# A change to a kernel

A Trainium2 kernel in raw Bass. Each change is traced through the code before it is run; then its result is given, and at the end why.

## The inputs

From the reference program:

~~~python
D_MODEL = 2048
BATCH = 1
SEQ = 256
DEPTH = 1
D_MIX = D_MODEL
D_RWKV = D_MIX // 2
RWKV_HEAD = 64
RWKV_HEADS = D_RWKV // RWKV_HEAD
D_POOL = D_MIX - D_RWKV
POOL_WINDOWS = (2, 4, 8, 16)
N_POOL_GROUPS = len(POOL_WINDOWS)
POOL_GROUP = D_POOL // N_POOL_GROUPS
DECAY_LORA = max(32, int(round(1.8 * D_RWKV ** 0.5 / 32)) * 32)
AAA_LORA = max(32, int(round(1.8 * D_RWKV ** 0.5 / 32)) * 32)
GATE_LORA = max(32, int(round(0.6 * D_RWKV ** 0.8 / 32)) * 32)
RWKV_SPLITS = (D_RWKV, 2 * D_RWKV, 3 * D_RWKV, 3 * D_RWKV + DECAY_LORA, 3 * D_RWKV + DECAY_LORA + AAA_LORA)
N_RWKV_COLS = 3 * D_RWKV + DECAY_LORA + AAA_LORA + GATE_LORA
D_IN = N_RWKV_COLS + D_POOL
D_FF = ((8 * D_MODEL // 3 + 255) // 256) * 256
CONV_WIDTH = 3
N_MOD = 6
RMS_EPS = 1e-6
GN_EPS = 64e-5
L2_EPS = 1e-12
ROPE_THETA = 500000.0
NORM_EPS = 1e-6
BLOCK = 128
MAX_POS_OFFSET = 1024
MLA_HEADS = D_MODEL // 128
MLA_NOPE = 128
MLA_ROPE = 64
MLA_V = 128
MLA_QK = MLA_NOPE + MLA_ROPE
def setup_inputs(seed=0):
    out = dict(first_inputs(seed))
    for name, value in second_inputs(seed + 1).items():
        if name != "x":
            out[name + "_2"] = value
    return out
def setup_inputs(seed=0):
    import zlib
    import numpy as np
    out = dict(_drawn_inputs(seed))
    spreads = {}
    factors = {'b_ada': 3.097,
     'w2': 2.704,
     'a0': 4.572,
     'ln_x_w': 4.393,
     'ln_x_b': 8.0,
     'pool_b': 8.0,
     'conv_b': 8.0,
     'g_pre_2': 4.044,
     'g_post_2': 5.399,
     'g_kv_2': 8.0}
    for name, (base, spread) in spreads.items():
        noise = np.random.default_rng([zlib.crc32(name.encode()), seed]).standard_normal(out[name].shape)
        drawn = base * np.exp(spread * noise) if base else spread * noise
        out[name] = jnp.asarray(drawn.astype(out[name].dtype))
    for name, factor in factors.items():
        out[name] = (out[name] * factor).astype(out[name].dtype)
    return out
~~~

## The kernel

This version passes the check below. Parts that the changes do not touch are left out, as marked.

~~~python
from contextlib import ExitStack
import concourse.bass as bass
from concourse import mybir
F32 = mybir.dt.float32
F32R = mybir.dt.float32r
I32 = mybir.dt.int32
ACT = mybir.ActivationFunctionType
ALU = mybir.AluOpType
AX = mybir.AxisListType
P = 128
T = 256
D = 2048
DT = D // P
RT = 8
CH = 64
DECAY = 0.6065306597126334
KB = 1024
BASE = 16512
C_ONES, C_ID, C_BLK, C_MU, C_LOW, C_LOWT, C_INVC = 0, 128, 256, 384, 640, 1408, 2176
# ... lines 20 to 25 stand in the diff
                  ("k_k", 8), ("k_a", 8), ("r_k", 8), ("ln_w", 8), ("ln_b", 8), ("pool_b", 8), ("pool_s", 8),
                  ("norm2_g", 16), ("conv", 88 * 3), ("conv_b", 88), ("norm_f", 16), ("g_pre", 16),
                  ("g_post", 16), ("g_kv", 4), ("freq", 4)):
    PAR[_name] = (sum(n for _, n in PAR.values()), _n)
N_PAR = sum(n for _, n in PAR.values())
class Book:
    def __init__(self):
        self.n = {}
    def up(self, name, k=1):
        self.n[name] = self.n.get(name, 0) + k
        return self.n[name]
    def at(self, name):
        return self.n.get(name, 0)
SLOTS = 4
UNIT, SLOT_OF, SLOT_BEFORE, WIDE, LANDED = {}, [], [], [], []
def lay_units():
    keys = [("in", q, c) for q in range(4) for c in range(3)] + [("rkv", k) for k in range(24)]
    first = len(keys)
    keys += [("w_out", k) for k in range(16)]
    for i in range(12):
        up = [("up", i, k) for k in range(8)] if i < 11 else []
# ... lines 47 to 52 left out
    for n, key in enumerate(keys):
        if n < 12:
            slot = (0, 1, 4, 5)[n % 4]
        else:
            slot = (n - 9 if n < first else n - first) % SLOTS
        UNIT[key] = n
        SLOT_OF.append(slot)
        SLOT_BEFORE.append(last.get(slot))
        WIDE.append(4 * (416, 512, 384)[key[2]] if key[0] == "in" else {("kv", 4): 1024}.get(key, 2048))
        landed[slot] += 32 if key[-1] == "qr" else 16
        LANDED.append(landed[slot])
        last[slot] = n
    return first, len(keys)
# ... lines 66 to 76 left out
DIL_AT = {key: p for p, key in enumerate(DILATED)}
SCORES_AT = {DIL_AT["dil", i, 6]: i for i in range(8)}
TURNED_AT = {p + 2: i for p, i in SCORES_AT.items()}
MIXED_AT = {p + 3: i for p, i in SCORES_AT.items()}
# ... lines 81 to 96 left out
def halves_behind(i):
    ups = {0: (2, 4, 5, 6, 7), 1: (1, 3, 5, 7), 10: (1, 3, 5, 6, 7)}.get(i, (1, 2, 3, 5, 6, 7) if i < 5 else (1, 3, 5, 6, 7))
    return ups, (0, 1, 2, 3) if 0 < i < 10 else (0, 1, 2) if i == 11 else ()
def quarter_loads():
    order, halves = [], []
    for i in range(12):
        ups, downs = halves_behind(i)
        for n in range(8 if i < 11 else 0):
            order.append(("up", i, n))
# ... lines 106 to 109 left out
    behind = {}
    for k in range(2, len(halves) // 2):
        behind.setdefault(order[halves[2 * k - 3] + 4], []).append(k)
    return behind
# ... lines 114 to 117 left out
def program(nc, xT_in, consts, att_consts, params, pos, w_ada, w_in, w2, a2, g2, pool_w, w_out, w_up, w_down,
            w_ada2, w_in2, w_kvb, w_mla, w_dil, w_o, out):
    ctx = ExitStack()
    with ctx:
        ctx.enter_context(nc.sbuf_tensor("arena", [P, (229344 - 16512) // 4 - 8], F32))
        def at(name, kb, shape, dt=F32):
            return nc.alloc_sbuf_tensor_at(name, shape, dt, offset=BASE + int(kb * KB))
# ... lines 125 to 134 left out
        AD = [at(f"ada{k}", 16 + 8 * k, [P, 2048]) for k in range(4)]
# ... lines 136 to 138 left out
        mod = at("mod", 92.5, [P, 9 * DT])
        cact = at("cact", 93.25, [P, 32])
        small = at("small", 93.5, [P, 64])
# ... lines 142 to 175 left out
        rk = [at(f"rk{b}", W0 + place, [P, 4, T]) for b, place in enumerate((16, 96))]
# ... lines 177 to 186 left out
        TOK = {w: at(f"{w}tok", W0 + 4 * k, [P, RT, P]) for k, w in enumerate("BKV")}
        Z = at("Z", W0 + 100, [P, 2, RT, CH])
# ... lines 189 to 197 left out
        sqx = [at(f"sqx{b}", W0 + place, [P, 4, T]) for b, place in enumerate((88, 72))]
        sqy = [at(f"sqy{b}", W0 + place, [P, 4, T]) for b, place in enumerate((92, 76))]
# ... lines 200 to 204 left out
        HH = [at(f"hid_high{b}", W0 + place, [P, 4, T], F32R) for b, place in enumerate((32, 88))]
        HL = [at(f"hid_low{b}", W0 + place, [P, 4, T], F32R) for b, place in enumerate((36, 92))]
        dacc = at("dacc", W0 + 40, [P, 2, D])
        rawu = [at(f"rawu{b}", W0 + 56 + 1.125 * b, [P, T + 2]) for b in range(4)]
        cva = [at(f"cva{b}", W0 + 61 + b, [P, T]) for b in range(4)]
        sil = at("sil", W0 + 66, [P, T])
        hfu = at("hfu", W0 + 67, [P, T])
# ... lines 212 to 217 stand in the diff
        CB = [at(f"c_wide{k}", W0 + place, [P, DT, 32]) for k, place in enumerate((107.75, 107))]
        ROW = [at(f"mod_row{k}", W0 + place, [P, 512]) for k, place in enumerate((109.75, 109))]
        acc2 = [at(f"acc2{b}", W0 + place, [P, 512]) for b, place in enumerate((106, 108, 104))]
        BH = at("mix_high", W0 + 32, [P, 8, T], F32R)
        BL = at("mix_low", W0 + 40, [P, 8, T], F32R)
        Y = at("Y", W0 + 48, [P, DT, T])
        CKH = at("ckv_high", W0 + 64, [P, 4, T], F32R)
        CKL = at("ckv_low", W0 + 68, [P, 4, T], F32R)
        sgl = [at(f"sgl{b}", W0 + place, [P, 2, T]) for b, place in enumerate((86, 88, 106))]
        sgz = [at(f"sgz{b}", W0 + place, [P, 2, T]) for b, place in enumerate((64, 66, 106))]
# ... lines 228 to 256 left out
        bank = [ctx.enter_context(nc.psum_tensor(f"bank{b}", [P, 512], F32)) for b in range(8)]
# ... lines 258 to 273 left out
        f_landed = sems("f_landed", 2)
        f_free = sem("f_free")
# ... lines 276 to 281 left out
        ada_sums = sem("ada_sums")
# ... lines 283 to 288 left out
        ada_free = sem("ada_free")
# ... lines 290 to 315 left out
        gates_ready = sem("gates_ready")
        y_ready = sem("y_ready")
# ... lines 318 to 326 stand in the diff
        def mod_col(t):
            return 4 * (t // 2) + DT * (t % 2) if t < 8 else 4 * t
# ... lines 329 to 331 left out
        def use(*key):
            use_of[key] = len(uses)
            uses.append(key)
        for tt in range(2):
# ... lines 336 to 346 left out
            for n in LEVELS[1:]:
                for hb in range(2):
                    use(tt, "T1", n, hb)
                for hb in range(2):
                    if n != LEVELS[-1]:
# ... lines 352 to 358 left out
            for c in range(2):
                for hb in range(2):
                    use(tt, "Z", c, hb)
# ... lines 362 to 365 left out
                use(tt, "Y", c)
# ... lines 367 to 371 left out
        @block.sync
        def _(sp):
# ... lines 374 to 385 left out
            def ada_rows(w, first, quarters=range(4)):
                for s in quarters:
                    if B.at("ada") >= 4:
                        sp.wait_ge(a_free, B.at("ada") - 3)
                    dst = AD[s][:, :].rearrange("p (j n) -> p j n", j=4)
                    src = w[512 * s:512 * s + 512, first:first + 512]
                    sp.dma_start(dst, src.rearrange("(j p) n -> p j n", p=P)).then_inc(a_landed[s], 16)
                    B.up("ada")
            def ada_quarter(w, first, q):
                k = B.up("adf") - 1
                if k >= 2:
                    sp.wait_ge(f_free, k - 1)
                dst = AF[k % 2][:, :].rearrange("p (j n) -> p j n", j=4)
                src = w[512 * q:512 * q + 512, first:first + 512]
                sp.dma_start(dst, src.rearrange("(j p) n -> p j n", p=P)).then_inc(f_landed[k % 2], 16)
            def first_turns(n):
                for _ in range(n):
                    k = B.up("adf") - 1
                    if k >= 2:
                        sp.wait_ge(f_free, k - 1)
                    t, eighth = divmod(k, 8)
                    block, turn = FIRST_TURNS[t]
                    src = (w_ada, w_ada2)[block][256 * eighth:256 * eighth + 256, 512 * turn:512 * turn + 512]
                    sp.dma_start(AE[k % 2][:, :].rearrange("p (j n) -> p j n", j=2),
                                 src.rearrange("(j p) n -> p j n", p=P)).then_inc(f_landed[k % 2], 16)
# ... lines 411 to 413 left out
            for t in range(8):
                if t % 2 == 0:
                    ada_rows(w_ada, P * mod_col(t))
# ... lines 417 to 421 left out
                else:
                    ada_rows(w_ada, P * mod_col(t), (0,))
                    in_rows(t // 2, 1)
                    ada_rows(w_ada, P * mod_col(t), (1,))
                    in_rows(t // 2, 2)
                    ada_rows(w_ada, P * mod_col(t), (2, 3))
# ... lines 428 to 436 left out
            for k in range(2, 24):
                load(("rkv", k), cols_of(w_in, P * k))
                if k == 5:
                    sp.wait_ge(gate_pe, 2)
                    sp.wait_ge(zp_ready, 8)
                    first_turns(2)
# ... lines 443 to 450 stand in the diff
            sp.wait_ge(gate_sp, 1)
            for k in range(2):
                load(("w_out", k), cols_of(w_out, P * k))
            ada_rows(w_ada, 2 * D + 512 * (N_EARLY - 9), (2, 3))
            sp.wait_ge(a_free, 4 * N_EARLY - 2)
            load(("w_out", 2), cols_of(w_out, 2 * P))
            sp.wait_ge(a_free, 4 * N_EARLY)
# ... lines 458 to 462 left out
            def ups(i, ks):
                for k in ks:
# ... lines 465 to 468 left out
            def quarter(i, q):
                w, first = (w_ada, 5 * D + 512 * i) if i < 4 else (w_ada2, 512 * (i - 4))
                ada_quarter(w, first, q)
            def behind(*key):
                for k in QUARTERS.get(key, ()):
# ... lines 474 to 478 left out
            for k in range(4, 8):
                ups(0, (k,))
                behind("up", 0, k)
            for i in range(1, 11):
                for k in range(8):
                    ups(i, (k,))
                    behind("up", i, k)
                for s in range(4):
                    downs(i - 1, (s,))
                    behind("down", i - 1, s)
# ... lines 489 to 492 left out
            def gate_rows(n):
                for _ in range(n):
                    k = B.up("gate") - 1
                    t, j = divmod(k, DT)
                    if k >= 2:
                        sp.wait_ge(g_free, k - 1)
                    c = 2 * D + 512 * t
                    sp.dma_start(AG[k % 2][:, :], w_ada2[P * j:P * j + P, c:c + 512]).then_inc(g_landed[k % 2], 16)
            for key in ATTENTION + [("gl", k) for k in range(2, 16)]:
# ... lines 502 to 504 left out
                if key[0] == "proj":
                    _, half, k = key
# ... lines 507 to 510 left out
                _, half, i, w = key
# ... lines 512 to 514 left out
                elif w == "qr":
# ... lines 516 to 523 left out
                elif w[0] == "q":
# ... lines 525 to 527 left out
                if half or i:
                    gate_rows({"kvb": 2, "q0": 1, "q1": 1, "z0": 2, "z1": 2}.get(w, 0))
            for key in DILATED:
                if key[0] == "dv":
                    _, half, g, q = key
                    c = 5696 + 2 * 3072 + 1024 * g + 512 * half
                    load(key, w_in2[512 * q:512 * q + 512, c:c + 512], kt=4, cols=512)
                elif key[0] == "dil":
                    _, i, n = key
                    c = 14912 if n == 6 else 5696 + (1, 0)[n % 2] * 3072 + n // 2 * 1024
                    load(key, cols_of(w_in2, i * P + c))
                elif key[0] == "glz":
# ... lines 540 to 551 left out
        @block.gpsimd
        def _(pool):
            for k, credit in enumerate(bank_free + list(x_free.values()) + [ada_free]):
# ... lines 555 to 559 left out
            def summed(o, src, n, first=0):
                for j in range(n):
                    pool.wait_ge(sq_done, B.up("sq_done"))
                    if j == 1:
                        after(pool.tensor_tensor(o[:, :], src[:, first, :], src[:, first + 1, :], ALU.add))
                    elif j:
                        after(pool.tensor_tensor(o[:, :], o[:, :], src[:, first + j, :], ALU.add))
            pool.wait_ge(act_to_dve, 1)
            for k in range(8):
# ... lines 569 to 579 left out
                after(pool.tensor_scalar(ztmp[:, :], cur[:, 16:272], 1.0 / win, None, ALU.mult))
                after(pool.tensor_tensor(ztmp[:, 0:16], cur[:, 16:32], cc(C_INVC + 16 * (k // 2), 16), ALU.mult))
# ... lines 582 to 588 stand in the diff
                        w = AE[k % 2][:, 512 * j:512 * j + 512]
                        col = cact[:, DT * block + 2 * eighth + j:DT * block + 2 * eighth + j + 1]
                        if eighth == j == 0:
                            ins = pool.tensor_scalar(acc_e[:, :], w, col, None, ALU.mult)
                        else:
                            after(pool.tensor_scalar(prod_e[:, :], w, col, None, ALU.mult))
                            ins = pool.tensor_tensor(acc_e[:, :], prod_e[:, :], acc_e[:, :], ALU.add)
# ... lines 596 to 598 left out
                    ins.then_inc(f_free, 1)
                    pool.wait_ge(f_free, k)
                pool.memset(small[:, 56:57], 0.0).then_inc(ada_sums, 1)
# ... lines 602 to 629 left out
            for turn in range(N_LATE):
                acc = acc_g[turn % 2]
                if turn >= 2:
                    pool.wait_ge(ada_full, N_EARLY + 1 + N_FFN + turn - 1)
                for j in range(DT):
                    k = DT * turn + j
                    pool.wait_ge(g_landed[k % 2], 16 * (k // 2 + 1))
                    o = acc if j == 0 else prod_g[:, :].rearrange("p (a b) -> p a b", a=2)
                    pool.tensor_scalar(o, AG[k % 2][:, :].rearrange("p (a b) -> p a b", a=2), cact[:, DT + j:DT + j + 1], None,
                                       ALU.mult).then_inc(g_free, 1)
                    pool.wait_ge(g_free, k + 1)
                    if j:
                        after(pool.tensor_tensor(acc, o, acc, ALU.add))
                pool.memset(small[:, 56:57], 0.0).then_inc(ada_sums, 1)
# ... lines 644 to 649 left out
        @block.tensor
        def _(pe):
# ... lines 652 to 658 left out
            def ada(*accs, n=4):
                pe.wait_ge(ada_sums, B.up("ada_sums", len(accs)))
                pe.wait_ge(ada_free, B.up("ada_free"))
                for k, acc in enumerate(accs):
                    for m in range(n):
                        part = acc[:, m * P:m * P + P] if len(acc.shape) == 2 else acc[:, m // 2, m % 2 * P:m % 2 * P + P]
                        mm = pe.matmul(bank[6][:, n * k + m:n * k + m + 1], part, cc(C_ONES, 1), start=True, stop=True)
                mm.then_inc(ada_full, 1)
            def mod_piece():
                t, q = divmod(B.up("piece") - 1, 5)
                if q == 4:
                    pe.wait_ge(row_done, t + 1)
                    for m in range(4):
                        mm = pe.matmul(bank[6][:, m:m + 1], ROW[home(t)][:, m * P:m * P + P], small[:, 39:40],
                                       start=True, stop=True)
                    mm.then_inc(ada_full, 1)
                    return
                if q == 0:
                    pe.wait_ge(ada_free, B.up("ada_free"))
                pe.wait_ge(a_landed[q], 16 * (t + 1))
                for j in range(4):
                    mm = pe.matmul(bank[6][32 * j:32 * j + 32, :], CB[home(t)][:, 4 * q + j, :],
                                   AD[q][:, 512 * j:512 * j + 512], start=q == 0, stop=q == 3, skip_group_check=True)
                mm.then_inc(a_free, 1)
# ... lines 683 to 686 left out
            def three(o, wh, wl, ah, al, first, last):
                pe.matmul(o, wh, ah, start=first, stop=False, skip_group_check=True)
# ... lines 689 to 720 left out
            def tiled(keys, first):
                for j in range(DT):
                    for b, key in enumerate(keys):
# ... lines 724 to 726 left out
                        if b == 0:
                            pe.wait_ge(h_ready, first + j + 1)
# ... lines 729 to 773 left out
            def in_units(q, c):
# ... lines 775 to 785 left out
                for b, m, col, cols in (((0, 0, 0, P), (0, 1, P, P), (1, 0, 288, P), (1, 1, 256, 32)),
                                        ((2, 0, 0, P), (2, 1, P, P), (3, 0, 2 * P, P), (3, 1, 3 * P, P)),
                                        ((5, 0, 0, P), (5, 1, P, P), (7, 0, 2 * P, P)))[c]:
                    ns = slice(col, col + cols)
# ... lines 790 to 793 left out
            for p in range(5):
                mod_piece()
            pe.wait_ge(inputs_landed, 48)
            rms_sum(sq, DT)
            for p in range(5):
                mod_piece()
            for q in range(3):
                mod_piece()
                for c in range(3):
                    mod_piece()
                    in_units(q, c)
                for p in range(6):
                    mod_piece()
# ... lines 807 to 849 left out
            for k in range(24):
                if k == 1:
                    second_stage()
                elif k == 8:
# ... lines 854 to 856 left out
                elif k == 10:
                    pe.wait_ge(zp_ready, 8)
                    pooled((3,))
                elif k == 18:
# ... lines 861 to 863 left out
                elif k == 20:
# ... lines 865 to 890 left out
            for tt in range(2):
# ... lines 892 to 894 left out
                for j in range(RT):
                    for n, (hb, c) in enumerate(((0, 0), (1, 1), (0, 1), (1, 0))):
# ... lines 897 to 902 left out
                mod_piece()
                def products(name, lhs):
                    for k in range(2):
                        o = [k_bank(tt, name, hb, k) for hb in range(2)]
                        for q in range(4):
                            j = 4 * k + q
                            for n, (hb, c) in enumerate(((0, 0), (1, 1), (0, 1), (1, 0))):
# ... lines 910 to 917 left out
                mod_piece()
# ... lines 919 to 926 left out
                mod_piece()
                products("M35", Kt)
                mod_piece()
# ... lines 930 to 935 left out
                for lv, n in enumerate(LEVELS[1:]):
                    for hb in range(2):
                        if lv:
                            in_sbuf(tt, "DX", LEVELS[lv], hb)
                            in_sbuf(tt, "DXT", LEVELS[lv], hb)
                        else:
                            in_sbuf(tt, "M1", hb)
# ... lines 943 to 949 stand in the diff
                            blocks((tt, "DX", n, hb), lambda j, c: XT[half[c], hb, j, :],
                                   lambda j, c: T1[half[c], hb, j, :])
                        blocks((tt, "DXT", n, hb), lambda j, c: T1[half[c], hb, j, :],
                               lambda j, c: XT[half[c], hb, j, :])
                    mod_piece()
                if tt == 0:
                    pe.wait_ge(bonus_ready, 2)
                    block_sums("bonus", lambda k: rk[k // 2][:, k % 2 * 2:k % 2 * 2 + 2, :])
                    mod_piece()
# ... lines 959 to 964 left out
                mod_piece()
# ... lines 966 to 968 left out
                for hb in range(2):
                    in_sbuf(tt, "DXT", LEVELS[-1], hb)
                for c in range(2):
# ... lines 972 to 981 left out
                    o = [k_bank(tt, "Z", c, hb) for hb in range(2)]
                    for j in range(RT):
                        for hb in range(2):
                            mm = pe.matmul(o[hb][rows, CH * j:CH * j + CH], AR[half[hb], 0, j, tt, rows],
                                           old[half[hb], j, :], start=True, stop=True)
                            if j == RT - 1:
# ... lines 988 to 1000 stand in the diff
                        for j in range(RT):
                            mm = pe.matmul(o[rows, CH * j:CH * j + CH], XT[rows, hb, j, :], Z[rows, hb, j, :],
                                           start=True, stop=True)
                        k_done(mm)
                    mod_piece()
                    for hb in range(2):
                        in_sbuf(tt, "U", c, hb)
                    k_done(pairs(os, lambda j, hb: TOK["B"][rows, j, half[hb]], lambda j, hb: U[rows, hb, j, :],
                                 False, True))
# ... lines 1010 to 1017 stand in the diff
            block_sums("mean", lambda k: rkv[:, 16 + 2 * k:18 + 2 * k, :])
            for p in range(2):
                mod_piece()
# ... lines 1021 to 1025 left out
            mod_piece()
# ... lines 1027 to 1029 left out
            for p in range(5):
                mod_piece()
# ... lines 1032 to 1035 left out
            for n, j in enumerate((8, 9, 10, 11, 12, 13, 14, 15, 0, 1, 2, 3, 4, 5, 6, 7)):
                if n == 0:
                    pe.wait_ge(y_ready, 1)
                elif n >= 8 and j % 2 == 0:
# ... lines 1040 to 1048 left out
            def tile_sums(o, total, squares, n, first, start=True):
                pe.matmul(o, cc(C_ONES), total[:, :], start=start, stop=False, skip_group_check=True)
                for j in range(n):
                    if first is not None:
                        pe.wait_ge(sq_done, first + j + 1)
# ... lines 1054 to 1058 left out
            def down(i, s):
# ... lines 1060 to 1069 left out
                if i < 10:
                    for tt, o in enumerate((bank[s], o2)):
# ... lines 1072 to 1096 left out
            for i in range(12):
                if i == 0:
                    tiled([("up", 0, k) for k in range(3)], 0)
                    std(("up", 0, 3), 3)
                elif i < 11:
# ... lines 1102 to 1109 left out
                if i:
# ... lines 1111 to 1114 left out
                    ada(*[acc2[t % 3] for t in ((i - 1,) if i < 11 else (10, 11))])
# ... lines 1116 to 1134 left out
            def turn(o, p):
# ... lines 1136 to 1139 left out
            def turned():
                for h in range(2):
                    pe.wait_ge(dve_to_pe, B.up("dve_to_pe"))
                    x_done(turn(x_bank(4 + h), Pr[:, h, :]))
# ... lines 1144 to 1152 left out
            def opening(half, i, behind):
                std(("mla", half, i, "qr"), 1)
                if behind:
                    turned()
                paired(("mla", half, i, "q0"), 2)
                if behind:
                    mixed()
                paired(("mla", half, i, "q1"), 3)
            for half in range(2):
                for i in range(4):
                    if 4 * half + i != 4:
                        opening(half, i, i > 0)
                    if 4 * half + i in (3, 4, 6):
                        ada(acc_g[(3, 4, 6).index(4 * half + i) % 2])
# ... lines 1167 to 1172 left out
                    for h in range(2):
                        ks = slice(256 * h, 256 * h + P)
                        for j in range(4):
                            three(bank[0][:, h * T:h * T + T], wh[:, j, ks], wl[:, j, ks], CKH[:, j, :], CKL[:, j, :],
# ... lines 1177 to 1216 left out
            for p, key in enumerate(DILATED):
                if key[0] == "dv":
                    values(key, 2 * (key[2] % 2))
                elif key[0] == "dil":
                    paired(key, key[2] % 4)
                elif key[0] == "glz":
# ... lines 1223 to 1233 left out
                if p in TURNED_AT:
                    pe.wait_ge(dve_to_pe, B.up("dve_to_pe"))
                    for g in range(3):
                        x_done(turn(x_bank(XB[g]), Pr[:, g, :]))
# ... lines 1238 to 1262 left out
        @block.scalar
        def _(act):
# ... lines 1265 to 1281 left out
            def mod_piece(k=1):
                for _ in range(k):
                    t, q = divmod(B.up("piece") - 1, 5)
                    if q == 3:
                        act.wait_ge(a_free, 4 * (t + 1))
                        act.activation(ROW[home(t)][:, :], bank[6][:, :], ACT.Copy).then_inc(row_done, 1)
                    elif q == 4:
                        act.wait_ge(ada_full, t + 1 + (t >= AFTER))
                        col = mod_col(t)
                        act.activation(mod[:, col:col + 4], bank[6][:, 0:4], ACT.Copy).then_inc(ada_free, 1)
# ... lines 1292 to 1302 left out
            def h_high(shift, hf):
                for j in range(DT):
                    from_dve()
                    act.activation(AH[:, j, :], hf[:, j, :], ACT.Identity, bias=mod[:, shift + j:shift + j + 1])\
                        .then_inc(act_to_dve, 1)
            act.wait_ge(par_landed, 16)
            act.activation(cact[:, 0:32], par[:, 0:32], ACT.Silu).then_inc(act_to_dve, 1)
            mod_piece(5)
            act.wait_ge(inputs_landed, 48)
            from_dve()
            rms(xT[:, :, :], 1.0 / D, sq[:, :, :])
            for p in range(4):
                if p:
                    mod_piece(5)
                ahead(UNIT["in", p, 2])
                mod_piece(5)
# ... lines 1319 to 1359 left out
            for k in range(24):
# ... lines 1361 to 1368 left out
                elif k == 18:
                    xw()
                    act.activation(hn[:, :, :], bank[5][:, 0:2 * DT], ACT.Sqrt).then_inc(x_free[5], 1)
                elif k == 21:
# ... lines 1373 to 1379 left out
            for tt in range(2):
                mod_piece(2)
                for w in "BKV":
                    for k in range(2):
# ... lines 1384 to 1394 stand in the diff
                    o, f = k_get(tt, "ZV", hb)
                    act.activation(Z[:, hb, :, :], o[:, :], ACT.Copy).then_inc(f, 1)
                mod_piece()
                for c in range(2):
# ... lines 1399 to 1402 left out
                            u = use_of["bonus", k]
                            act.wait_ge(k_free[u % NK], u // NK + 1)
# ... lines 1405 to 1411 stand in the diff
                    mod_piece(2)
            act.activation(AH[:, 8:16, :], yp[:, :, :], ACT.Copy).then_inc(act_to_dve, 1)
# ... lines 1414 to 1419 left out
            mod_piece(2)
# ... lines 1421 to 1423 left out
            mod_piece()
            for k in range(4):
# ... lines 1426 to 1430 left out
                elif k == 2:
                    mod_piece(4)
            mod_piece()
# ... lines 1434 to 1438 left out
            root(4, rstd, 1.0 / D)
# ... lines 1440 to 1475 left out
            for s in range(4):
                if s == 1:
                    act.wait_ge(f_free, 8 * N_FIRST + 4 * N_TURNS)
# ... lines 1479 to 1499 left out
            root(4, rsty, 1.0 / D, 2)
# ... lines 1501 to 1503 left out
            root(7, rstx, 1.0 / D)
# ... lines 1505 to 1551 left out
            def opening(half, i, behind):
                taken_qr(half, i)
                if behind:
# ... lines 1555 to 1557 left out
                if behind:
# ... lines 1559 to 1598 left out
            def high_tiles(k):
                tiles = slice(2 * k - 2 if k > 6 else 0, 2 * k)
                act.wait_ge(sgl_free, 16 + k)
                act.activation(AH[:, tiles, :], Y[:, tiles, :], ACT.Copy).then_inc(act_to_dve, 1)
            for p, key in enumerate(DILATED):
# ... lines 1604 to 1619 left out
                if key[0] == "dv":
                    _, _, g, q = key
# ... lines 1622 to 1626 left out
                elif key[0] == "dil":
                    _, i, n = key
# ... lines 1629 to 1659 left out
        def _(v):
            B = Book()
            f32 = lambda t: t.bitcast(F32)
            def seq(ins):
                ins.then_inc(dve_seq, 1)
                v.wait_ge(dve_seq, B.up("dve_seq"))
# ... lines 1666 to 1691 left out
            def with_bias(turns, col, n):
                v.wait_ge(ada_free, turns + 1)
                seq(v.tensor_tensor(mod[:, col:col + n], mod[:, col:col + n], pr("b_ada", col, n), ALU.add))
            def ada_take(col, n=4):
                v.wait_ge(ada_full, N_EARLY + 1 + B.up("ada_full"))
                v.tensor_tensor(mod[:, bass.ds(col, n)], bank[6][:, 0:n], par[:, bass.ds(col + PAR["b_ada"][0], n)],
                                ALU.add).then_inc(ada_free, 1)
# ... lines 1699 to 1703 left out
            def modulated(p):
# ... lines 1705 to 1709 left out
                for j in js:
                    v.tensor_scalar(hf[:, j, :], hf[:, j, :], gs[:, j:j + 1], mod[:, j:j + 1], ALU.mult, ALU.add)\
# ... lines 1712 to 1716 left out
            def h_tiles(shift, hf, third, rstd=rstd):
                for j in range(DT + 2):
# ... lines 1719 to 1723 left out
                    if j >= 2:
                        from_act()
                        k = j - 2
                        v.scalar_tensor_tensor(AL[:, k, :], hf[:, k, :], mod[:, shift + k:shift + k + 1], f32(AH[:, k, :]),
# ... lines 1728 to 1781 left out
            def chunk_sums(first, n):
                for j in range(first, first + n):
# ... lines 1784 to 1820 left out
            for k in range(24):
# ... lines 1822 to 1830 left out
                elif k == 4:
                    chunk_sums(0, 4)
                elif k == 6:
                    chunk_sums(4, 4)
                elif k == 8:
                    pooled((0, 1, 2))
                elif k == 10:
# ... lines 1838 to 1845 left out
                elif k == 16:
                    for rows, first in ((slice(0, CH), 0), (slice(CH, P), CH)):
                        seq(v.tensor_copy(cmask[rows, 0:14, :], con[rows, C_MU:C_MU + 14 * P].rearrange(
                            "p (m n) -> p m n", m=14)[:, :, first:first + CH]))
                        seq(v.tensor_copy(cmask[rows, 14, :], con[rows, C_ID + first:C_ID + first + CH]))
                elif k == 18:
# ... lines 1852 to 1856 left out
                elif k == 20:
# ... lines 1858 to 1860 left out
                elif k == 21:
                    a_and_b()
                elif k == 23:
# ... lines 1864 to 1876 left out
            seq(v.memset(S[0][:, :, :], 0.0))
            def mask(k, n):
# ... lines 1879 to 1884 stand in the diff
            for tt in range(2):
                if tt:
# ... lines 1887 to 1897 left out
                for k in range(2):
                    for hb in range(2):
                        o, f = k_get(tt, "M35", hb, k)
                        v.tensor_tensor(M35[:, hb, 4 * k:4 * k + 4, :, :].rearrange("p q m n -> p q (m n)"),
# ... lines 1902 to 1907 stand in the diff
                            o, f = k_get(tt, "DX", n, hb)
# ... lines 1909 to 1914 stand in the diff
                        v.tensor_tensor(bon[:, 2 * k:2 * k + 2, :], o[:, :].rearrange("p (a b) -> p a b", a=2),
                                        vT[:, 2 * k:2 * k + 2, :], ALU.mult).then_inc(f, 1)
                for hb in range(2):
                    act_moved(tt, "ZV", hb)
                for c in range(2):
                    rows = slice(CH * c, CH * c + CH)
                    n = 2 * tt + c
# ... lines 1922 to 1927 stand in the diff
                    v.tensor_tensor(S[(n + 1) % 2][:, :, :], stmp[:, :, :],
                                    pc[:, :, n].unsqueeze(2).broadcast_to([P, RT, CH]), ALU.mult).then_inc(dve_to_pe, 1)
                    v.wait_ge(dve_to_pe, 7 + n + 1)
                    act_moved(tt, "YS", c)
# ... lines 1932 to 1940 stand in the diff
            for k in range(4):
                o, f = k_get("mean", k)
# ... lines 1943 to 1971 left out
            with_bias(N_EARLY + 1, 2 * DT, 3 * DT)
            seq(v.scalar_tensor_tensor(gs[:, :], mod[:, 4 * DT:5 * DT], 1.0, pr("norm2_g", 0, DT), ALU.add, ALU.mult))
# ... lines 1974 to 1989 left out
            for k in range(16):
# ... lines 1991 to 1993 left out
                elif k in (5, 11):
                    angle(k // 8, ang[:, k // 8, :], 0.0, 0.0)
                unit("w_out", k)
                seq(v.scalar_tensor_tensor(xT[:, k, :], bank[k % 4][:, 0:T], mod[:, 2 * DT + k:2 * DT + k + 1],
                                           xT[:, k, :], ALU.mult, ALU.add))
                v.scalar_tensor_tensor(xT[:, k, :], bank[k % 4][:, T:2 * T], mod[:, 2 * DT + k:2 * DT + k + 1],
# ... lines 2000 to 2009 left out
            h_tiles(3 * DT, hf2, ("up", 0, 2))
# ... lines 2011 to 2042 left out
            def turn_half():
                h = B.up("turn_half") - 1
                turn, (q, m) = h // 8, divmod(h % 8, 2)
                k = 8 * N_FIRST + h // 2
                if m == 0:
                    v.wait_ge(f_landed[k % 2], 16 * (k // 2 + 1))
                acc = acc2[turn % 3][:, :]
                for j in (2 * m, 2 * m + 1):
                    col = cact[:, (0 if turn < 4 else DT) + 4 * q + j:(0 if turn < 4 else DT) + 4 * q + j + 1]
                    w = AF[k % 2][:, 512 * j:512 * j + 512]
                    if q == j == 0:
                        seq(v.tensor_scalar(acc, w, col, None, ALU.mult))
                    elif j < 3:
                        seq(v.scalar_tensor_tensor(acc, w, col, acc, ALU.mult, ALU.add))
                    else:
                        v.scalar_tensor_tensor(acc, w, col, acc, ALU.mult, ALU.add).then_inc(f_free, 1)
                        v.wait_ge(f_free, k + 1)
                if h % 8 == 7:
                    v.memset(small[:, 56:57], 0.0).then_inc(ada_sums, 1)
# ... lines 2062 to 2095 left out
            def add_turned(s):
                v.wait_ge(turned_sums, s + 1)
                for k in range(4 * s, 4 * s + 4):
                    m = k % 4 // 2
                    o = bank[TURN_BANK[s]] if m else bank[s]
                    ins = v.scalar_tensor_tensor(xT[:, k, :], o[:, k % 2 * T:k % 2 * T + T],
                                                 mod[:, 5 * DT + k:5 * DT + k + 1], xT[:, k, :], ALU.mult, ALU.add)
# ... lines 2103 to 2108 left out
            v.wait_ge(ada_free, N_EARLY + 1 + 10 + 1)
# ... lines 2110 to 2136 left out
            v.wait_ge(ada_free, N_EARLY + 1 + N_FFN + 1)
# ... lines 2138 to 2259 left out
            def gated_y(k):
                v.wait_ge(gates_ready, k + 1)
                v.tensor_tensor(Y[:, k, :], Y[:, k, :], sgl[k // 2 % 3][:, k % 2, :], ALU.mult).then_inc(sgl_free, 1)
# ... lines 2263 to 2269 left out
            def low_tiles(k):
                tiles = slice(2 * k - 2 if k > 6 else 0, 2 * k)
                from_act()
                v.tensor_tensor(AL[:, tiles, :], Y[:, tiles, :], f32(AH[:, tiles, :]), ALU.subtract).then_inc(h_ready, 1)
            for p, key in enumerate(DILATED):
# ... lines 2275 to 2326 left out
                elif key[0] == "dproj":
# ... lines 2328 to 2337 left out
                    v.tensor_tensor(flat(Y)[:, o], flat(Y)[:, o], flat(af), ALU.add).then_inc(sgl_free, 1)
                    v.wait_ge(sgl_free, B.up("sgl_free"))
            low_tiles(8)
            v.wait_ge(ada_free, N_EARLY + 1 + N_FFN + N_LATE + 1)
            v.tensor_tensor(gs[:, :], mod[:, 8 * DT:9 * DT], pr("g_post", 0, DT), ALU.mult).then_inc(dve_to_act, 1)
# ... lines 2343 to 2353 left out
def constants():
    import numpy as np
    i = np.arange(P)
    row, col = i[:, None], i[None, :]
# ... lines 2358 to 2374 left out
        before = near & ((col >= row) if m == 1 else True)
# ... lines 2376 to 2385 left out
    for first, sign in ((0, -1), (16, 1)):
# ... lines 2387 to 2425 left out
~~~

## The check

Each version is built for the chip and then run in the instruction-level simulator with its race detector on. The run must end, and the outputs must be finite and agree with the reference within bounds. A version can fail by a data race, a semaphore race, a deadlock, NaN or inf, wrong values, a read of memory that it has not written, or a refusal by the build. The simulator fills memory that was never written with NaN and refuses most reads of bytes that still belong to an earlier tile.

## Change 1, to the kernel above

~~~diff
--- before.py
+++ after.py
@@ -20,6 +20,31 @@
 C_WKV = 2240
 C_ATT = 4 * 384
 LEVELS = (1, 2, 4, 8, 16, 32)
+def level_pieces(tt, lv):
+    return 2 if lv == 4 or (tt, lv) == (0, 0) else 1
+def eighths_behind(where, tt, at=0):
+    return {"masks": 1, "level": 2 if tt == 0 and at > 0 else 1, "Z": 2, "Y": 1}[where]
+def eighth_loads():
+    pieces, eighths = [], []
+    for tt in range(2):
+        pieces += ["piece"] * 4
+        eighths += [len(pieces)] * eighths_behind("masks", tt)
+        for lv in range(5):
+            pieces += ["piece"] * level_pieces(tt, lv)
+            eighths += [len(pieces)] * eighths_behind("level", tt, lv)
+        pieces += ["piece"] * (2 - tt)
+        for c in range(2 - tt):
+            eighths += [len(pieces)] * eighths_behind("Z", tt)
+            pieces += ["piece"] * 2
+            if tt == 0:
+                eighths += [len(pieces)] * eighths_behind("Y", tt)
+    behind = {}
+    for k in range(2, len(eighths)):
+        p = eighths[k - 2]
+        p = p // 5 * 4 + min(p % 5, 4)
+        behind.setdefault(p + 3, []).append(k)
+    return {p: len(ks) for p, ks in behind.items()}, len(eighths)
+EIGHTHS, N_EIGHTHS = eighth_loads()
 WINDOWS = (2, 4, 8, 16)
 PAR = {}
 for _name, _n in (("c", 16), ("c_2", 16), ("b_ada", 144), ("norm1_g", 16), ("mu", 27), ("w0", 8), ("a0", 8),
@@ -212,6 +237,7 @@
         AE = [at(f"ade{k}", 4 * k, [P, 1024]) for k in range(2)]
         acc_e = at("acc_e", 8, [P, 512])
         prod_e = at("prod_e", 12, [P, 512])
+        acc_s = [at(f"acc_s{k}", 10 + 2 * k, [P, 512]) for k in range(3)]
         AG = [at(f"adg{k}", W0 + 100 + 2 * k, [P, 512]) for k in range(2)]
         prod_g = at("prod_g", W0 + 104, [P, 512])
         acc_g = [at("acc_g0", W0 + 106, [P, 2, T])[:, :, :], at("acc_g1", W0 + 99, [P, 10, T])[:, 0:10:9, :]]
@@ -318,9 +344,9 @@
         turned_sums = sem("turned_sums")
         block = ctx.enter_context(nc.Block())
         XB = (4, 5, 7)
-        N_EARLY, N_FIRST, N_TURNS, N_FFN, N_LATE = 8 + 11, 1, 12, 11, 4
-        FIRST_TURNS = ((0, 16 + 3),)
-        AFTER = 8 + 4
+        N_EARLY, N_POOL, N_FIRST, N_TURNS, N_FFN, N_LATE = 8 + 8, 1, 4, 12, 11, 4
+        FIRST_TURNS = ((0, 19), (0, 16), (0, 17), (0, 18))
+        AFTER = 8 + 6
         IN_COLS = (3072, 3488, 4000, 4384)
         def home(t):
             return 0 if t >= 8 else 1
@@ -443,8 +469,11 @@
                 elif k in (8, 9, 11, 12, 14, 15):
                     first_turns(1)
             sp.wait_ge(unit_done, FIRST_PART)
-            for t in range(N_EARLY - 9):
-                ada_rows(w_ada, 2 * D + 512 * t)
+            for p in range(4 * (N_EARLY - 9)):
+                ada_rows(w_ada, 2 * D + 512 * (p // 4), (p % 4,))
+                if p == 3:
+                    first_turns(2)
+                first_turns(EIGHTHS.get(p, 0))
             sp.wait_ge(ada_full, AFTER + 1)
             sp.dma_start(xT[:, :, :], xT_in.rearrange("(j p) t -> p j t", p=P)).then_inc(x_back, 16)
             ada_rows(w_ada, 2 * D + 512 * (N_EARLY - 9), (0, 1))
@@ -582,7 +611,7 @@
                 pool.tensor_tensor(zp[:, k, :], ztmp[:, :], src[:, 16:272], ALU.subtract).then_inc(zp_ready, 1)
                 pool.wait_ge(zp_ready, k + 1)
             k = 0
-            for t, (block, _) in enumerate(FIRST_TURNS):
+            for block, _ in FIRST_TURNS[:N_POOL]:
                 for eighth in range(8):
                     pool.wait_ge(f_landed[k % 2], 16 * (k // 2 + 1))
                     for j in range(2):
@@ -943,7 +972,8 @@
                             in_sbuf(tt, "M24", hb, 0)
                             in_sbuf(tt, "M24", hb, 1)
                         blocks((tt, "T1", n, hb), lambda j, c: M24[half[c], hb, j, 0, :], lambda j, c: X[half[c], hb, j, :])
-                    mod_piece()
+                    if level_pieces(tt, lv) == 2:
+                        mod_piece()
                     for hb in range(2):
                         in_sbuf(tt, "T1", n, hb)
                         if n != LEVELS[-1]:
@@ -988,13 +1018,11 @@
                                 k_done(mm)
                     k_done(pairs(k_bank(tt, "YS", c), lambda j, hb: old[half[hb], j, :],
                                  lambda j, hb: AR[half[hb], 1, j, tt, rows], True, True))
-                    mod_piece()
                     os, oy = k_bank(tt, "S", c), k_bank(tt, "Y", c)
                     pairs(os, lambda j, hb: TOK["K"][rows, j, half[hb]], lambda j, hb: TOK["V"][rows, j, half[hb]],
                           True, False)
                     pairs(oy, lambda j, hb: TOK["V"][rows, j, half[hb]], lambda j, hb: M35[rows, hb, j, 1, :],
                           True, False)
-                    mod_piece()
                     for hb in range(2):
                         in_sbuf(tt, "Z", c, hb)
                         o = k_bank(tt, "U", c, hb)
@@ -1010,8 +1038,8 @@
                     k_done(pairs(oy, lambda j, hb: U[rows, hb, j, :], lambda j, hb: M24[rows, hb, j, 1, :],
                                  False, True))
                     mod_piece()
-                    if n == 0:
-                        ada(acc_e)
+                    if n == 2:
+                        ada(*acc_s, acc_e)
             for k in ("S", "Y"):
                 in_sbuf(1, k, 1)
             pe.wait_ge(dve_to_pe, B.up("dve_to_pe", 4))
@@ -1384,11 +1412,11 @@
                         o, f = k_get(tt, "tr", w, k)
                         act.activation(TOK[w][:, 4 * k:4 * k + 4, :], o[:, :], ACT.Copy).then_inc(f, 1)
                 mod_piece(2)
-                for n in LEVELS[1:]:
+                for lv, n in enumerate(LEVELS[1:]):
                     for hb in range(2):
                         o, f = k_get(tt, "T1", n, hb)
                         act.activation(T1[:, hb, :, :], o[:, :], ACT.Copy).then_inc(f, 1)
-                    mod_piece(2)
+                    mod_piece(level_pieces(tt, lv))
                 if tt == 0:
                     mod_piece()
                 for hb in range(2):
@@ -1405,7 +1433,6 @@
                     o, f = k_get(tt, "YS", c)
                     act.activation(rkv[:, 16:24, CH * n:CH * n + CH], o[:, :].rearrange("p (a b) -> p a b", a=RT),
                                    ACT.Copy).then_inc(f, 1)
-                    mod_piece(2)
                     for hb in range(2):
                         o, f = k_get(tt, "U", c, hb)
                         act.activation(U[rows, hb, :, :], o[rows, :], ACT.Copy).then_inc(f, 1)
@@ -1879,6 +1906,27 @@
                 return cmask[:, k, :].bitcast(I32).unsqueeze(1).broadcast_to([P, n, CH])
             def heads(t, n=RT):
                 return t.rearrange("p (a b) -> p a b", a=n)
+            def eighths(n):
+                for _ in range(n):
+                    first = B.up("eighth") - 1
+                    turn, eighth = divmod(first, 8)
+                    k = 8 * N_POOL + first
+                    if first == 0:
+                        v.wait_ge(ada_sums, N_POOL)
+                    v.wait_ge(f_landed[k % 2], 16 * (k // 2 + 1))
+                    acc = acc_s[turn][:, :]
+                    for j in range(2):
+                        col = cact[:, 2 * eighth + j:2 * eighth + j + 1]
+                        w = AE[k % 2][:, 512 * j:512 * j + 512]
+                        if eighth == j == 0:
+                            seq(v.tensor_scalar(acc, w, col, None, ALU.mult))
+                        elif j == 0:
+                            seq(v.scalar_tensor_tensor(acc, w, col, acc, ALU.mult, ALU.add))
+                        else:
+                            v.scalar_tensor_tensor(acc, w, col, acc, ALU.mult, ALU.add).then_inc(f_free, 1)
+                            v.wait_ge(f_free, k + 1)
+                    if eighth == 7:
+                        v.memset(small[:, 59:60], 0.0).then_inc(ada_sums, 1)
             LOW, LOWT = 2, 8
             both = cmask[:, 0:2, :].rearrange("p a b -> p (a b)").unsqueeze(1).broadcast_to([P, 4, P])
             v.wait_ge(dve_to_pe, 7)
@@ -1902,6 +1950,7 @@
                                         heads(o[:, :], 4), both, ALU.mult).then_inc(f, 1)
                 if tt == 0:
                     v.memset(small[:, 61:62], 0.0).then_inc(bonus_go, 1)
+                eighths(eighths_behind("masks", tt))
                 for lv, n in enumerate(LEVELS[1:]):
                     for hb in range(2):
                         if n != LEVELS[-1]:
@@ -1909,6 +1958,7 @@
                             v.copy_predicated(X[:, hb, :, :], mask(LOW + lv + 1, RT), heads(o[:, :])).then_inc(f, 1)
                         o, f = k_get(tt, "DXT", n, hb)
                         v.copy_predicated(XT[:, hb, :, :], mask(LOWT + lv + 1, RT), heads(o[:, :])).then_inc(f, 1)
+                    eighths(eighths_behind("level", tt, lv))
                 if tt == 0:
                     for k in range(4):
                         o, f = k_get("bonus", k)
@@ -1922,6 +1972,8 @@
                     for hb in range(2):
                         o, f = k_get(tt, "Z", c, hb)
                         v.tensor_tensor(Z[rows, hb, :, :], heads(o[rows, :]), Z[rows, hb, :, :], ALU.add).then_inc(f, 1)
+                    if n < 3:
+                        eighths(eighths_behind("Z", tt))
                     o, f = k_get(tt, "S", c)
                     v.tensor_tensor(stmp[:, :, :], heads(o[:, :]), S[n % 2][:, :, :], ALU.add).then_inc(f, 1)
                     act_moved(tt, "S", c)
@@ -1932,9 +1984,11 @@
                     o, f = k_get(tt, "Y", c)
                     y = rkv[:, 16:24, CH * n:CH * n + CH]
                     v.tensor_tensor(y, heads(o[:, :]), y, ALU.add).then_inc(f, 1)
-                    if n == 0:
+                    if n < 2:
+                        eighths(eighths_behind("Y", tt))
+                    elif n == 2:
                         v.wait_ge(ada_full, AFTER + 1)
-                        v.tensor_copy(mod[:, 76:80], bank[6][:, 0:4]).then_inc(ada_free, 1)
+                        v.tensor_copy(mod[:, 64:80], bank[6][:, 0:16]).then_inc(ada_free, 1)
             act_moved(1, "U", 1, 0)
             act_moved(1, "U", 1, 1)
             v.memset(small[:, 62:63], 0.0).then_inc(gate_sp, 1)
~~~

### Trace

1. Hunks in diff order.
 - Header: `level_pieces`, `eighths_behind` and `eighth_loads` build `EIGHTHS` and `N_EIGHTHS`.
 - Memory: `acc_s` adds three 2 KiB tiles at 10, 12 and 14 KB.
 - Constants: N_EARLY 19→16, N_POOL 1, N_FIRST 4, AFTER 14, four `FIRST_TURNS`.
 - SP: 28 row loads interleaved with `first_turns` (`a_free`, `f_free`, `f_landed`).
 - Pool: only turn 0.
 - PE: fewer `mod_piece` calls in the levels, two fewer per chunk; `ada(*acc_s, acc_e)` at n == 2.
 - ACT: matching piece counts.
 - DVE: `eighths` at four places; the copy of bank 6 widens to `mod[:, 64:80]`.

2. Do the eighths add up? For tt=0: masks 1, levels 1+2+2+2+2=9, Z 4, Y 2, so 16. For tt=1: 1+5+2=8. The total is 24, three turns of 8. DVE calls Z for n<3 (6) and Y for n<2 (2), masks twice, levels 14: also 24. SP issues 8 in the rkv loop (2+6), 2 at p == 3, and 22 through EIGHTHS if every key is below 28.

3. Keys by hand. The piece counts per eighth are 4,6,7,7,8,8,9,9,11,11,13,13,15,15,15,17,21,22,23,24,25,27,28,28. Mapping `p // 5 * 4 + min(p % 5, 4)` plus 3 over the first 22 gives 7,8,9,9,10,10,11,11,12,12,14,14,15,15,15,17,20,21,22,23,23,25. The largest is 25, within range(28), so no load is lost and f_landed reaches all 32. `ada_quarter` then resumes at k=32, equal to `8 * N_FIRST + h // 2` at h=0, and the ACT wait 32+48=80 agrees.

4. Do PE and ACT issue equally many pieces? Before the tt loop, the printed PE lines give 5+5+3·10=40, and ACT gives 5+5+30=40: eight turns. In tt=0, PE does 4, levels 2+1+1+1+2=7, bonus 1, one before Z, and 2 per chunk: 17. In tt=1: 4+6+1+4=15. ACT does 2+2, the same level counts, 1 for tt=0, 1 after ZV, then 2 per chunk: 17 and 15. The tails are 8 on each side (PE 2+1+5; ACT 2+1+4+1). 40+32+8=80=16·5, so the counts meet.

5. Can the new order stall PE against ACT? Chunk tt=0, c=0 holds piece indexes 13 and 14, q=3 and q=4. PE does q=3 after its U products; ACT copies U, then waits `a_free` and copies the row. PE's q=4 waits `row_done`, which ACT posts without needing later PE work. In a level, ACT's pieces follow its T1 copies, and PE needs nothing else from ACT until the next level. No cycle appears.

6. Does `ada` sit at the right turn? After tt=1, c=0 PE has done 17+4+6+1+2=30 pieces in the loop, six turns, so 14 overall. `ada_full` is 14, and the call makes it 15 = AFTER+1. The credit on `ada_free` plus 14 ACT releases is 15, which PE's fifteenth booking asks for. DVE's release makes 16, and turn 14's q=0 asks for 16. ACT at t=14 waits 14+1+1=16: 14 turns, ada, and turn 14. `with_bias` waits 18 = 1+16+1. All agree.

7. Are the sums complete when `ada` reads them? PE waits `ada_sums` 4: one from Pool, three from DVE. The third DVE memset comes in the second Z eighth at n=2, before DVE needs Y, and PE's Y products precede `ada`. Each final accumulation is closed by `v.wait_ge(f_free, k + 1)` before the memset, so the data is complete, not merely issued.

8. Are the columns right? `acc_s` holds turns 16, 17, 18 and `acc_e` turn 19; bank 6 columns 0..15 go to mod 64..79. `mod_col` for t=8..15 fills 32..63. SP's source columns for turns 8..15 are `2 * D + 512 * (t - 8)`, the last from the split load with `N_EARLY - 9` = 7. No column is missed or doubled.

9. Can SP, DVE and PE wait in a ring? SP, before eighth j+2, waits for eighth j to be consumed. It then has issued four more row loads than the piece count recorded at j, so PE can reach that point. The other way: DVE at eighth j needs SP to reach the key from eighth j-2, where load p+3 waits until p loads are consumed.
 - First: eighths 0 and 1 come at p == 3, whose row load needs only the earlier turns consumed.
 - Middle: eighth 14, the second Z at n=1, needs 15 pieces; those end chunk 0, and PE has passed them to make chunk 1's Z.
 - Last: eighth 23 needs 27 pieces, all before the Z of n=2.
 No ring.

10. Memory. `acc_s[1]` at 12..14 KB lies on `prod_e`. Is Pool finished? DVE's first eighth does `v.wait_ge(ada_sums, N_POOL)`, and Pool raises it after `pool.wait_ge(f_free, k)` at k=8; that accumulation itself waited for its product. The Trainium skill says consecutive Pool instructions do not synchronise the cores, but a semaphore wait does, and these are waits. `acc_s[0]` and `acc_s[2]` fall in the xT span (the reload covers 16 KiB if it starts at 0); other tenants at 10..12 and 14..16 KB are in unprinted lines. The xT reload waits `ada_full` ≥ 15, after PE has read all four accumulators and DVE has left AE.

11. Are AE halves reused safely? k=8 waits f_free ≥ 7, so k=6 was read; DVE then waits f_landed[0] ≥ 80, five completions of 16. One load per slot semaphore is in flight, which satisfies the Trainium skill's advice of one semaphore per in-flight slot. AE fill k+2 never overtakes a reader.

12. DVE operations. First trip: `tensor_scalar` starts acc under `seq`; the second product reads it after that wait and its own end is waited on f_free. The Trainium skill states that a Vector read after write needs a semaphore despite the drain; each link has one. Operands are fp32 in SBUF with `[P, 1]` scalars from `cact`, all starting at partition 0. `small[:, 59:60]` is a marker; its other uses, if any, are unprinted.

13. Mixed increments: f_free takes Pool's 8, then DVE's, separated by the `ada_sums` wait. `ada_sums` from later Pool turns needs `gate_rows`, which SP issues much later. The removed pieces carried their own `a_free`, `row_done` and `ada_free` handshakes, rebalanced in step 4. PE's `ada` writes bank 6 after ACT's release and before DVE's.

14. Weighing: the riskiest access is DVE writing `acc_s[1]` over Pool's `prod_e`, closed by the `ada_sums` wait; the riskiest schedule is the load interleave, closed by the counts of step 9. The residual doubt is hidden tenants of the two gaps. A pass is forecast.

Verdict before the run: it passes the check (chance of passing: 85 in 100).

### Result

The version passed the check. It also gave the right result on a Trainium2 chip.

## Why change 1 passed

A near version failed with a semaphore race:

~~~text
SemaphoreRace: DVE (I-22395) increments semaphore 120:f_free from 8 to 9 and is not ordered after Pool (I-1622)'s wait for it >= 8, which can be met by Pool (I-1620) (incremented it to 8) and also by this update: on hardware the wait may pass after either.
~~~

From that version to this one:

~~~diff
--- before.py
+++ after.py
@@ -1912,4 +1912,6 @@
                     turn, eighth = divmod(first, 8)
                     k = 8 * N_POOL + first
+                    if first == 0:
+                        v.wait_ge(ada_sums, N_POOL)
                     v.wait_ge(f_landed[k % 2], 16 * (k // 2 + 1))
                     acc = acc_s[turn][:, :]
~~~

The riskiest point is the hand-over of `f_free` from Pool to DVE. Pool now sums only `FIRST_TURNS[:N_POOL]`, one turn of eight increments, and ends with a wait that the message prints as >= 8. DVE's `eighths` then raises the same semaphore from 8 to 9.

Data order alone does not protect that wait. SP loads eighth 8 after `sp.wait_ge(f_free, k - 1)`, only >= 7, and DVE's `f_landed` wait for it orders DVE after neither Pool's eighth increment nor Pool's wait. In the near version DVE (I-22395) could therefore increment unordered with Pool (I-1622)'s wait, which Pool (I-1620) should meet. The rule behind the message: an increment that can also meet a wait, and is ordered neither after that wait nor after the increments that the wait counts, is a race.

The lines that differ, `if first == 0:` with `v.wait_ge(ada_sums, N_POOL)`, close it. Pool's memset raises `ada_sums` after its last `f_free` wait, so every DVE increment follows that wait. The same line orders DVE's write of `acc_s[1]` at 12 KB after Pool's reads of `prod_e` at 12 KB.

Likely harm without it, not run on a chip: Pool's wait passes early, before its last add has landed. The passing version gave the right result on the chip.

The trace in hindsight. The forecast was right. Step 13 decided it: Pool's 8, then DVE's, "separated by the `ada_sums` wait". Step 14 ranks the `prod_e` overlap above it, but names the same closing line.

Step 5, "PE needs nothing else from ACT until the next level", is false: at tt=0, lv 0 the pieces are loop indexes 4 and 5, and index 5 (q=0) waits `ada_free`, which ACT posts for index 4 in that same level. No ring results.

Step 9, "four more row loads than the piece count", is false past the first turn: 27 pieces map to 22 loads and 26 are issued. Four more than the mapped count is right.

Step 10 left unprinted tenants open; the pass shows no clash in these runs. Its k=8 rested on a left-out increment, which the message's >= 8 supports.

To carry over. When a second engine takes over incrementing a semaphore that the first engine still waits on, check that its first increment is ordered after the first engine's last wait, or after the increments that this wait counts, for example by a signal raised after that wait; an order on the loaded data need not give this.
